# A change to a kernel

A Trainium2 kernel in raw Bass. Each change is traced through the code before it is run; then its result is given, and at the end why.

## The inputs

From the reference program:

~~~python
D_MODEL = 1024
BATCH = 1
SEQ = 512
DEPTH = 2
D_FF = 2816
MLSTM_HEADS = 4
MLSTM_HEAD_DIM = 64
MLSTM_WIDTH = MLSTM_HEADS * MLSTM_HEAD_DIM
MLSTM_CHUNK = 64
SSM_HEADS = 8
SSM_HEAD_DIM = 64
SSM_WIDTH = SSM_HEADS * SSM_HEAD_DIM
SSM_STATE = 128
SSM_GROUPS = 2
SSM_CONV = 4
SSM_CONV_DIM = SSM_WIDTH + 2 * SSM_GROUPS * SSM_STATE
SSM_CHUNK = 128
DIFF_HEADS = 4
DIFF_QK_DIM = 32
DIFF_V_DIM = 64
DIFF_WIDTH = DIFF_HEADS * DIFF_V_DIM
Q_BLOCK = 128
REL_BUCKETS = 32
REL_MAX_DIST = 128
D_MIX = MLSTM_WIDTH + SSM_WIDTH + DIFF_WIDTH
IN_SPLIT_SIZES = (MLSTM_WIDTH, MLSTM_WIDTH, MLSTM_WIDTH, MLSTM_WIDTH, MLSTM_HEADS, MLSTM_HEADS,
                  SSM_WIDTH, SSM_CONV_DIM, SSM_HEADS,
                  2 * DIFF_HEADS * DIFF_QK_DIM, 2 * DIFF_HEADS * DIFF_QK_DIM, DIFF_WIDTH)
D_IN = sum(IN_SPLIT_SIZES)
NORM_EPS = 1e-6
DEPTH_2 = 1
GRID_W = 64
CTX_LEN = 256
MIX_WIDTH = D_MODEL
DN_WIDTH = MIX_WIDTH // 2
DN_HEADS = 4
DN_HEAD_DIM = DN_WIDTH // DN_HEADS
def setup_inputs(seed=0):
    out = dict(first_inputs(seed))
    for name, value in second_inputs(seed + 1).items():
        if name != "x":
            out[name + "_2"] = value
    return out
def setup_inputs(seed=0):
    import zlib
    import numpy as np
    out = dict(_drawn_inputs(seed))
    spreads = {}
    factors = {'ssm_conv_b': 5.277,
     'ctx_2': 6.973,
     'c_ctx_2': 8.0,
     'b_mod_2': 8.0,
     'norm1_2': 8.0,
     'norm2_2': 8.0,
     'a_log_2': 3.73,
     'dn_norm_2': 8.0,
     'pool_scale_2': 4.297,
     'norm_f_2': 2.827}
    for name, (base, spread) in spreads.items():
        noise = np.random.default_rng([zlib.crc32(name.encode()), seed]).standard_normal(out[name].shape)
        drawn = base * np.exp(spread * noise) if base else spread * noise
        out[name] = __import__('jax').numpy.asarray(drawn.astype(out[name].dtype))
    for name, factor in factors.items():
        out[name] = (out[name] * factor).astype(out[name].dtype)
    return out
~~~

## The kernel

This version passes the check below. Parts that the changes do not touch are left out, as marked.

~~~python
import math
import numpy as np
import concourse.bass as bass
import concourse.mybir as mybir
from concourse.alu_op_type import AluOpType as ALU
F32 = mybir.dt.float32
FR = mybir.dt.float32r
U32 = mybir.dt.uint32
ACT = mybir.ActivationFunctionType
AX = mybir.AxisListType.X
T = 512
D = 1024
# ... lines 13 to 19 stand in the diff
SLOT = 2048
CONSTS = ["ident", "one", "b32", "GE", "GT", "LE", "LT", "NEGU", "I2"]
def const_arrays():
    p = np.arange(128)[:, None]
    j = np.arange(128)[None, :]
    c = {
        "ident": p == j, "one": np.ones((128, 128)), "b32": (p // 32 == j // 32) / 32.0,
        "GT": p > j, "LE": p <= j, "LT": p < j, "GE": p >= j,
        "NEGU": np.where(p <= j, 0.0, BIG), "I2": p % 64 == j % 64,
# ... lines 29 to 38 left out
    for g, w in enumerate((2, 4, 8, 16)):
# ... lines 40 to 58 left out
    out, at = {}, 0
# ... lines 60 to 63 left out
class Count:
    def __init__(self, nc, name, k):
        self.sem, self.n, self.value, self.k = nc.alloc_semaphore(name), 0, {}, k
    def tick(self, key, by=1):
        self.n += by
        assert self.value.setdefault(key, self.n) == self.n, key
        return self.sem, by
    def at(self, key):
        return self.sem, (self.value.get(key, 1) if self.k.counting else self.value[key])
# ... lines 73 to 75 left out
    def tick(self, key, by=1):
        return self.count.tick((self.name, key), by)
    def at(self, key):
        return self.count.at((self.name, key))
class Eng:
    def __init__(self, h):
        self.h, self.seen = h, {}
    def wait_ge(self, *points):
        for sem, v in points:
            if self.seen.get(sem.name, 0) < v:
                self.seen[sem.name] = v
                self.h.wait_ge(sem, v)
# ... lines 88 to 90 left out
class Ring:
    def __init__(self, k, name, slots, before=None):
        self.slots, self.count, self.released = slots, 0, {}
        self.landed = [k.count(f"{name}{i}") for i in range(len(slots))]
        self.before = before or {}
# ... lines 96 to 98 left out
    def place(self, n):
        return n % len(self.slots)
    def last(self, n):
        return n - len(self.slots)
    def free(self, e, n):
        i = self.place(n)
        if n >= len(self.slots):
            for c, key in self.released.get(self.last(n), ()):
                e.wait_ge(c.at(key))
        else:
            for c, key in self.before.get(i, ()):
                e.wait_ge(c.at(key))
    def load(self, e, n, src, w=SLOT):
        i = self.place(n)
        self.free(e, n)
        e.h.dma_start(self.slots[i][:, 0:w], src).then_inc(*self.landed[i].tick(n, 16))
    def at(self, n):
        return self.landed[self.place(n)].at(n)
    def slot(self, n, w=SLOT):
        return self.slots[self.place(n)][:, 0:w]
class Once(Ring):
    def __init__(self, k, name, slots, once, pairs):
        super().__init__(k, name, slots)
        self.both = {}
        self.wide = {a: k.at(k.where[slots[a][0].tensor.name] + slots[a][0].offset, 2 * SLOT) for a, b in pairs if self.joined(k, a, b)}
        self.turns = [i for p in pairs for i in p]
        assert sorted(self.turns + list(once)) == list(range(len(slots)))
    def joined(self, k, a, b):
        a, b = self.slots[a], self.slots[b]
        at = [k.where[x[0].tensor.name] + x[0].offset for x in (a, b)]
        return len(a) == len(b) == 1 and at[0] + SLOT == at[1]
    def place(self, n):
        m = n - len(self.slots)
        return n if m < 0 else self.turns[m % len(self.turns)]
    def last(self, n):
        m = n - len(self.slots)
        return self.turns[m] if m < len(self.turns) else n - len(self.turns)
    def load(self, e, n, src):
        i, c = self.place(n), 0
        self.free(e, n)
        for part in self.slots[i]:
            w = part.shape[1]
            e.h.dma_start(part, src[:, c:c + w]).then_inc(*self.landed[i].tick(n if c + w == SLOT else (n, c), 16))
            c += w
    def load_two(self, e, n, src):
        i = self.place(n)
        if n >= len(self.slots) and i in self.wide:
            self.free(e, n)
            self.free(e, n + 1)
            e.h.dma_start(self.wide[i], src).then_inc(*self.landed[i].tick(n, 16))
            self.both[n + 1] = n
        else:
            self.load(e, n, src[:, 0:SLOT])
            self.load(e, n + 1, src[:, SLOT:2 * SLOT])
    def at(self, n):
        n = self.both.get(n, n)
        return self.landed[self.place(n)].at(n)
    def chunk(self, n, c):
        if n >= len(self.slots):
            a = self.place(n & ~1)
            if a in self.wide:
                c += 4 * (n & 1)
                return self.wide[a][:, c * 512:c * 512 + 512]
        for part in self.slots[self.place(n)]:
# ... lines 163 to 187 left out
class Space:
    def __init__(self, *regions):
        self.regions, self.used = regions, [0] * len(regions)
    def get(self, n):
        n = (n + 7) // 8 * 8
        for i, r in enumerate(self.regions):
            if self.used[i] + n <= r.shape[1]:
                self.used[i] += n
                return r[:, self.used[i] - n:self.used[i]]
        raise MemoryError(n)
class Kernel:
# ... lines 199 to 205 stand in the diff
        self.ring = Ring(self, "w_landed", [al(SLOT) for _ in range(NSLOT)])
        self.kst = al(128 * len(CONSTS))
        self.K = {n: self.kst[:, i * 128:(i + 1) * 128] for i, n in enumerate(CONSTS)}
        self.CO = {n: i * 128 for i, n in enumerate(CONSTS)}
        self.sel = al(512)
        self.coff, cn = offsets(COLS)
        self.roff, rn = offsets(ROWS)
        self.cols, self.oms = al(cn), al(16)
        self.rowsf = al(max(rn, SLOT))
        self.rows = self.rowsf[:, 0:rn]
# ... lines 216 to 218 left out
        self.sw = v3(self.fr(al(1024)), 32)
        self.swh, self.swl = self.sw[:, :, 0:16], self.sw[:, :, 16:32]
        self.xT = v3(al(4096), 8)
        self.hTf = al(4096)
        self.hT = v3(self.hTf, 8)
        self.rstd = al(512)
        self.b4f = al(2048)
        self.bias4 = v3(self.b4f, 4)
        self.ctxS = v3(al(1024), 8)
        self.two = [al(512), al(512)]
# ... lines 229 to 234 stand in the diff
        self.hd = nc.dram_tensor("h_scratch", [T, D], F32)
        self.idd = nc.dram_tensor("idx_scratch", [1024], U32)
        self.vd = nc.dram_tensor("val_scratch", [1024], F32)
        self.Fd = nc.dram_tensor("F_scratch", [4, 128, 640], F32)
    def count(self, name):
        if name not in self.counts:
            self.counts[name] = Count(self.nc, name, self)
        return self.counts[name]
    def at(self, a, n, dt=F32):
        h = self.nc.alloc_sbuf_tensor_at(f"b{self.nbuf}", [128, n], dt, offset=MEM_AT + 4 * a)
        self.nbuf += 1
        self.where[h.name] = a
        return h[:, :]
    def al(self, n):
        if n >= 512:
# ... lines 250 to 256 stand in the diff
    def fr(self, ap):
        return self.at(self.where[ap.tensor.name] + ap.offset, ap.shape[1], FR)
    def parts(self, hi, lo, n=512):
        h, l = v3(self.fr(hi), 8), v3(self.fr(lo), 8)
        return lambda k: (h[:, k, 0:n], l[:, k, 0:n])
    def col(self, n, i=0, w=1):
        return self.cols[:, self.coff[n][0] + i:self.coff[n][0] + i + w]
    def row(self, n):
        return self.rows[:, self.roff[n][0]:self.roff[n][0] + self.roff[n][1]]
# ... lines 266 to 270 left out
class Stage:
    def __init__(self, k, kind, name):
        self.k, self.name = k, name
        self.P, self.S, self.V, self.G = (Part(k.count(f"{kind}_{n}"), name) for n in ("sums", "acts", "vecs", "pools"))
        self.ends = []
        self.two, self.nacc, self.rstd = k.two, k.nacc, k.rstd
        self.small_to = None
        self.lo = self.V
    def enter(self, e):
        for c, key in self.before.ends:
# ... lines 281 to 286 left out
    def __init__(self, kind, n, half, src, tag, nf=8):
        self.kind, self.n, self.half, self.src, self.tag, self.nf = kind, n, half, src, tag, nf
class Dense(Stage):
    after, presplit = None, False
# ... lines 291 to 294 left out
    def add(self, kind, src, w, tag, nf=8):
        n = self.k.ring.reserve(1)
        for half in range(2):
# ... lines 298 to 312 left out
    def load_sp(self, e, i):
        it = self.items[i]
        if it.half == 0:
            self.k.ring.load(e, it.n, *it.src)
    def views(self, i):
        it, u = self.items[i], (self.g0 + i) % 3
        slot = self.k.ring.slot(it.n, it.src[1])
# ... lines 320 to 328 left out
        it = self.items[i]
        return self.P.at(("sum", i + 1 if it.kind == "tok" and it.half == 0 else i))
    def split_act(self, e, i):
        hi, lo, src = self.views(i)
        e.wait_ge(self.k.ring.at(self.items[i].n))
# ... lines 334 to 339 left out
    def split_lo(self, e, i):
# ... lines 341 to 343 left out
        if self.items[i].half:
            self.k.ring.released[self.items[i].n] = [(self.lower(j), ("lo", j)) for j in (i - 1, i)]
# ... lines 346 to 360 left out
        half = self.items[i].half
# ... lines 362 to 407 left out
    def norm_act(self, e, bank, n):
        act(e, self.k.warm[:, 1:2], self.k.warm[:, 0:1], ACT.Sqrt)
        e.wait_ge(self.P.at("spread"))
        act(e, self.rstd[:, 0:n], bank[:, 0:n], ACT.Sqrt).then_inc(*self.S.tick("rstd"))
# ... lines 412 to 422 left out
    def scale_dve(self, e, n, src, dst, scale_col, shift_col=None, full=None, behind=()):
        r = self.rstd[:, 0:n]
        e.wait_ge(self.S.at("rstd"))
# ... lines 426 to 443 left out
    def small_pe(self, e, bank, w, n, src):
        W = self.k.sw[:, 8 * w:8 * w + 8, :]
# ... lines 446 to 469 left out
class Begin(Dense):
    def __init__(self, k):
        super().__init__(k, "begin", "start")
        self.items = []
        self.dma = {n: k.count(f"in_{n}") for n in ("cols", "k_const")}
        self.dx = [k.count(f"in_x{i}") for i in range(4)]
        self.ends = [(self.V, ("add", 7))]
# ... lines 477 to 480 left out
    def act(self, e):
        k, A, after = self.k, self.k.A, self.after
        e.h.dma_start(k.cols, A["cols"]).then_inc(*self.dma["cols"].tick(0, 16))
        for i in range(4):
            e.h.dma_start(k.xT[:, 2 * i:2 * i + 2, :], v3(A["xt"], 8)[:, 2 * i:2 * i + 2, :]).then_inc(*self.dx[i].tick(0, 16))
        e.h.dma_start(k.kst, A["k_const"]).then_inc(*self.dma["k_const"].tick(0, 16))
# ... lines 487 to 489 left out
        e.wait_ge(self.dma["cols"].at(0))
# ... lines 491 to 497 left out
    def dve(self, e):
        k, after = self.k, self.after
        e.h.memset(k.warm, 1.0).then_inc(*self.V.tick("warm"))
        after.split_dve(e, 0)
        e.wait_ge(self.dma["cols"].at(0))
# ... lines 503 to 509 left out
class Modulation(Stage):
    def __init__(self, k, host):
# ... lines 512 to 516 left out
        self.load = {}
        self.dma = {n: k.count(f"in_{n}") for n in ("k_oh", "rel_bias", "k_neg", "smallw", "rows", "F_out", "bias", "crow")}
        self.ends = [(self.V, "Ac"), (self.dma["F_out"], 0)]
    def consts(self, e):
        e.wait_ge(self.host.before.dma["k_const"].at(0), self.dma["rows"].at(0))
    def after_item(self, n):
        st = {5: [("begin", 0), ("small", 0)], 7: [("rel", 0)], 9: [("rel", 1), ("silu", 0)], 10: [("relout", 0)],
              72: [("MOD", 0)]}
        out = st.get(n, [])
        j, r = divmod(n - 11, 5)
        if 0 <= j < 12 and r < 4:
            if r % 2 == 0:
                self.load[2 * j + r // 2] = self.k.ring.reserve(1)
            out = out + [("mod", 4 * j + r)]
        return out
    def sp(self, e, name, i):
        k, A = self.k, self.k.A
        if name == "begin":
            for h in range(4):
                r = slice(32 * h, 32 * h + 32)
                e.h.dma_start(self.oh[r, :], A["k_oh"]).then_inc(*self.dma["k_oh"].tick(h - 3, 16))
                e.h.dma_start(self.rb[r, :], A["rel_bias"]).then_inc(*self.dma["rel_bias"].tick(h - 3, 16))
            e.h.dma_start(self.neg, A["k_neg"]).then_inc(*self.dma["k_neg"].tick(0, 16))
            e.h.dma_start(self.smw, A["smallw"]).then_inc(*self.dma["smallw"].tick(0, 16))
            e.h.dma_start(k.rows, A["rows"]).then_inc(*self.dma["rows"].tick(0, 16))
            e.h.dma_start(self.crow, A["crow"]).then_inc(*self.dma["crow"].tick(0, 16))
        elif name == "mod" and i % 2 == 0:
            self.k.ring.load(e, self.load[i // 2], self.k.A["wmod"][i // 2])
    def pe(self, e, name, i):
        k, B = self.k, self.k.bank
        if name == "rel":
            if i == 0:
                e.wait_ge(self.dma["k_oh"].at(0), self.dma["rel_bias"].at(0), self.host.S.at("rstd"))
# ... lines 550 to 558 left out
    def act(self, e, name, i):
        k, A = self.k, self.k.A
        if name == "small":
            e.wait_ge(self.dma["smallw"].at(0))
            e.h.copy(k.swh, v3(self.smw, 32)).then_inc(*self.S.tick("swh"))
        elif name == "silu":
            e.wait_ge(self.dma["crow"].at(0))
# ... lines 566 to 568 left out
    def dve(self, e, name, i):
# ... lines 570 to 579 left out
        elif name == "rel":
            c0, n = ((0, 512), (512, 128))[i]
            for h in range(4):
                e.wait_ge(self.P.at(("F", i, h)), self.dma["k_neg"].at(0))
# ... lines 584 to 588 left out
        elif name == "mod":
            n = self.load[i // 2]
            w = k.ring.slot(n)[:, 1024 * (i % 2):1024 * (i % 2) + 1024]
            e.wait_ge(k.ring.at(n), self.V.at("silu"))
# ... lines 593 to 598 left out
            if i % 2:
                k.ring.released[n] = [(self.V, ("mod", i, 1 if i < 16 else 0))]
# ... lines 601 to 610 left out
    def pool(self, e, name, i):
        k = self.k
        if name == "relout":
            e.wait_ge(self.V.at(("F", 1, 3)))
            e.h.dma_start(k.Fd.ap().rearrange("h p x -> p h x"), self.F).then_inc(*self.dma["F_out"].tick(0, 16))
            e.wait_ge(self.dma["F_out"].at(0))
            src = bass.AP(tensor=k.Fd, offset=127, ap=[[639, 128], [128 * 640, 4], [1, 512]])
            e.h.dma_start(k.bias4, src).then_inc(*self.dma["bias"].tick(0, 16))
# ... lines 619 to 685 left out
class Delta(Stage):
# ... lines 687 to 689 left out
    def __init__(self, k, name, nt, kT, Kt, Vt, qT, ab, O, groups, parts, al, host=None):
        super().__init__(k, "delta", name)
        self.ready, self.after = host is None, None
        self.nt, self.kT, self.Kt, self.Vt, self.qT, self.ab, self.O, self.host = nt, kT, Kt, Vt, qT, ab, O, host
        w8 = lambda: v3(k.al(8 * nt), nt)
        self.a, self.beta, self.x, self.e_, self.u, self.d = (w8() for _ in range(6))
        self.nb, self.eg, self.bt, self.tail, self.etot = (w8() for _ in range(5))
# ... lines 697 to 713 left out
        self.ends = [(self.V, (s, j, self.last)), (self.P, (s, j, "state")), (self.S, (s, j, "r")),
                     (self.G, (s, j, "mask"))]
# ... lines 716 to 754 left out
    def old(self, r, j):
# ... lines 756 to 759 left out
    def piece(self, step, j):
        return self.O[:, self.tile(step, j), (j % 4) * 128:(j % 4) * 128 + 128]
# ... lines 762 to 774 left out
    def half(self, j):
        return (0, 64) if j < 4 else (64, 0)
    def pe_step(self, e, name, r):
        k, P, S, V, G, K = self.k, self.P, self.S, self.V, self.G, self.k.K
# ... lines 779 to 781 left out
        if name == "cum":
            B = k.bank[7]
            if self.host:
                self.host.enter(e)
                e.wait_ge(self.host.S.at("rstd"))
# ... lines 787 to 795 left out
        for j in J if name not in self.SETUP else ():
            q = j % self.m
            B = self.B[q]
            if name == "ex":
                lam = K["LE"] if j < 4 else K["GE"]
                e.wait_ge((G if r and self.ready else V).at((s, j, "XB")))
                if r:
                    e.wait_ge(V.at((*self.old(r, j), "off")))
                else:
                    e.wait_ge(S.at("etot"))
                    if self.host is None and j < 4:
                        e.wait_ge(self.before.V.at(("pool", 3)), self.before.S.at(("mT", 3)))
                mm(e, B[:, 128:256], self.XB[q], lam).then_inc(*P.tick((s, j, "ex")))
            elif name == "kk":
                kh = self.kT[:, j % 4, self.cs(s, j)]
                e.wait_ge(S.at((s, j, "Ex")))
                if r:
                    e.wait_ge(V.at((*self.old(r, j), self.last)))
# ... lines 814 to 878 left out
        P, S, V = self.P, self.S, self.V
        R = (slice(0, 64), slice(64, 128))
        (L, M), (B, C) = ([x[j % self.m] for j in pair] for x in (self.LB, self.B))
        I, lo = self.AI[pair[0] % self.m // 2], 64 if lev < 4 else 128
# ... lines 883 to 899 left out
    def act_step(self, e, name, r):
        k, P, S, V = self.k, self.P, self.S, self.V
# ... lines 902 to 920 left out
        elif name == "cum":
            B = k.bank[7]
            e.wait_ge(P.at("cum"))
            act(e, self.eg, v3(B[:, 0:n8], nt), ACT.Exp).then_inc(*S.tick("eg"))
            act(e, self.tail, v3(B[:, n8:2 * n8], nt), ACT.Exp).then_inc(*S.tick("tail"))
            act(e, self.etot, v3(B[:, 2 * n8:3 * n8], nt), ACT.Exp).then_inc(*S.tick("etot"))
        for j in J if name not in self.SETUP else ():
# ... lines 928 to 932 left out
            elif name == "kk" and not self.ready:
# ... lines 934 to 936 left out
                if r:
                    e.wait_ge(P.at((*self.old(r, j), "state")))
# ... lines 939 to 963 left out
    def weights(self, e, r, j, part):
        K, s = self.k.K, self.rounds[r][0]
        if r:
            e.wait_ge(self.P.at((*self.old(r, j), "ex")))
        ts(e, self.XB[j % self.m], K["GT"] if j < 4 else K["LT"], self.sc(self.x, s, j), ALU.mult).then_inc(
            *part.tick((s, j, "XB")))
    def dve_step(self, e, name, r):
        k, P, S, V, G, K = self.k, self.P, self.S, self.V, self.G, self.k.K
# ... lines 972 to 1007 left out
        for j in J if name not in self.SETUP else ():
# ... lines 1009 to 1043 left out
            elif name == "Y" and not self.zero(s):
                e.wait_ge(P.at((s, j, "kS")))
                stt(e, self.R[q], B[:, 256:384], self.sc(self.eg, s, j), self.value(s, j), ALU.mult, ALU.subtract).then_inc(
                    *V.tick((s, j, "R")))
            elif name == "wu" and self.qT is not None:
                o = self.piece(s, j)
                e.wait_ge(S.at((s, j, "r")))
                stt(e, o, B[:, 384:512], self.sc(self.eg, s, j), o, ALU.mult, ALU.add).then_inc(*V.tick((s, j, "o1")))
# ... lines 1052 to 1064 left out
    def pool_step(self, e, name, r):
        k, S, G = self.k, self.S, self.G
# ... lines 1067 to 1086 left out
        elif name == "tr" and self.ready:
            h = self.HALVES[1]
            e.wait_ge(self.after.lower(r - 1).at(("lo", r - 1)) if r else self.after.G.at(("gate", 3)))
            for j in J:
                q = j % self.m
                e.wait_ge(self.V.at((s, j, "Q")))
                if r:
                    e.wait_ge(self.P.at((*self.old(r, j), "lev", 5)))
                tt(e, self.LB[q][h, 128:192], self.Q[q][h, h], k.K["I2"][h, 0:64], ALU.add).then_inc(*G.tick((s, j, "T", 0)))
        elif name == "lev0" and self.ready and self.kept(s):
            for j in J:
                q, c = j % self.m, slice((j % 4) * 128, (j % 4) * 128 + 128)
                K_ = self.Kt[:, self.tile(s, j), c]
                if r:
                    e.wait_ge(self.P.at((*self.old(r, j), "state")))
# ... lines 1102 to 1105 left out
class Context(Conv):
# ... lines 1107 to 1115 left out
        self.two, self.rstd = [al(256), al(256)], al(256)
# ... lines 1117 to 1121 left out
        self.dma = k.count("in_ctx")
        self.ends = [(self.V, "S0"), (self.S, ("turn", 3)), (self.P, ("turn", 3))]
# ... lines 1124 to 1148 left out
    def pe(self, e, name, i):
        k, P, S, V, B = self.k, self.P, self.S, self.V, self.k.bank
# ... lines 1151 to 1153 left out
        elif name == "small":
            e.wait_ge(self.host.S.at("rstd"))
# ... lines 1156 to 1176 left out
    def act(self, e, name, i):
        k, P, S, V, B = self.k, self.P, self.S, self.V, self.k.bank
        if name == "load":
            e.h.dma_start(self.cT, v3(k.A["ctxt"], 8)).then_inc(*self.dma.tick(0, 16))
# ... lines 1181 to 1196 left out
    def dve(self, e, name, i):
        k, P, S, V, B = self.k, self.P, self.S, self.V, self.k.bank
# ... lines 1199 to 1203 left out
        elif name == "scale":
            e.wait_ge(S.at("rstd"))
# ... lines 1206 to 1208 left out
            stt(e, t, self.cT[:, i, :], k.Ac[:, i:i + 1], self.rstd, ALU.mult, ALU.mult).then_inc(*V.tick(("unshifted", i)))
# ... lines 1210 to 1226 left out
class FFN(Dense):
# ... lines 1228 to 1254 left out
        self.ends = [(self.V, ("add", 7)), (self.P, ("sum", self.mine[-1]))]
# ... lines 1256 to 1269 left out
    def sp(self, e):
        for name, i in self.steps():
            if name == "sum":
                if i == 1 and self.before.name == "start":
                    e.wait_ge(self.before.dx[0].at(0))
# ... lines 1275 to 1309 left out
    def pre_act(self, e, k):
        e.wait_ge(self.before.x_there(k))
# ... lines 1312 to 1319 left out
    def pe(self, e):
        k, P, S, V = self.k, self.P, self.S, self.V
        for name, i in self.steps():
            if name == "guest":
                self.guest.pe(e, *i)
            elif name == "norm":
                if self.before.name == "start":
                    e.wait_ge(self.before.dma["k_const"].at(0))
                self.norm_pe(e, k.bank[7], 512, self.before.V.at(("add", 7)))
            elif name == "sum":
# ... lines 1330 to 1337 left out
                elif self.before.name[:3] == "ffn":
                    e.wait_ge(self.before.read(self.before.mine[n - 4]))
# ... lines 1340 to 1352 left out
        k, P, S, V = self.k, self.P, self.S, self.V
# ... lines 1354 to 1386 left out
    def dve(self, e):
        k, P, S, V = self.k, self.P, self.S, self.V
        self.enter(e)
        for name, i in self.steps():
# ... lines 1391 to 1403 left out
            elif name == "read" and tag[0] == "gate":
                f = tag[1]
                e.wait_ge(P.at(("sum", i)), S.at("rstd"))
                if f >= 2:
                    e.wait_ge(V.at(("silu", f - 2)))
                tt(e, self.g[f % 2], self.bank(i)[:, :], k.rstd, ALU.mult).then_inc(*V.tick(("g", f)))
            elif name == "read" and tag[0] == "up":
# ... lines 1411 to 1415 left out
                tt(e, t, t, k.rstd, ALU.mult).then_inc(*V.tick(("scaled", f)))
# ... lines 1417 to 1431 left out
class Mixer(Dense):
# ... lines 1433 to 1492 left out
        self.ends = [(self.V, ("add", 7)), (self.P, ("sum", len(self.items) - 1))]
# ... lines 1494 to 1506 left out
    def pre_act(self, e, c):
# ... lines 1508 to 1510 left out
        e.wait_ge(self.before.x_there(c))
# ... lines 1512 to 1525 left out
    def raw_read(self, e, i):
        e.wait_ge(self.P.at(("sum", i)), self.V.at("xzero"))
        tt(e, self.put(i), self.k.bank[self.bank(i)][:, :], self.k.rstd, ALU.mult).then_inc(*self.V.tick(("put", i, 0)))
# ... lines 1529 to 1568 left out
        for which, h in self.SSM.get(i, ()):
# ... lines 1570 to 1663 left out
        kind, blk, half = self.items[i].tag
# ... lines 1665 to 1691 left out
    def pe(self, e):
        k, P, S, V, G, K, B = self.k, self.P, self.S, self.V, self.G, self.k.K, self.k.bank
        for name, i in self.steps():
# ... lines 1695 to 1768 left out
            elif name == "mA":
                h, r0 = i, (i % 2) * 64
                qh, kh = self.qk[r0:r0 + 64, h // 2, :], self.qk[r0:r0 + 64, 2 + h // 2, :]
# ... lines 1772 to 1898 left out
    def wide(self, s):
# ... lines 1900 to 1905 left out
        half = self.items[i].half
# ... lines 1907 to 1921 left out
        k, P, S, V, B = self.k, self.P, self.S, self.V, self.k.bank
# ... lines 1923 to 1955 left out
        P, S, V, B = self.P, self.S, self.V, self.k.bank
# ... lines 1957 to 1974 left out
        P, S, V, B = self.P, self.S, self.V, self.k.bank
# ... lines 1976 to 1995 left out
    def act(self, e):
        k, P, S, V, G, B = self.k, self.P, self.S, self.V, self.G, self.k.bank
        self.enter(e)
        for name, i in self.steps():
# ... lines 2000 to 2148 left out
            elif name == "parts":
                e.wait_ge(P.at(("turn", {0: 1, 6: 7}.get(i, i))))
# ... lines 2151 to 2170 left out
    def dve(self, e):
        k, P, S, V, K, B, G = self.k, self.P, self.S, self.V, self.k.K, self.k.bank, self.G
        self.enter(e)
        for name, i in self.steps():
# ... lines 2175 to 2329 left out
            elif name == "sS":
                e.wait_ge(P.at(("sS", i)), S.at("wexp"))
                e.h.tensor_copy(self.St[:, 0, :], self.wide(0)).then_inc(*V.tick(("S", i, 1)))
                for t in (1, 2):
                    new, old = self.St[:, t, :], self.St[:, t - 1, :]
                    e.wait_ge(V.at(("S", i, t)))
                    tt(e, v3(new, 4), v3(old, 4), self.per_head(self.eT, t, i), ALU.mult).then_inc(*V.tick(("kept", i, t)))
                    e.wait_ge(V.at(("kept", i, t)))
                    tt(e, new, self.wide(t), new, ALU.add).then_inc(*V.tick(("S", i, t + 1)))
            elif name == "sI":
                e.wait_ge(P.at(("sI", i)), S.at("wexp"))
                for t in range(1, 4):
                    s = self.St[:, t - 1, :]
                    tt(e, v3(s, 4), v3(self.wide(t - 1), 4), self.per_head(self.eL, t, i), ALU.mult).then_inc(
# ... lines 2344 to 2375 left out
        V, S, l = self.V, self.S, self.l
# ... lines 2377 to 2383 left out
            e.h.tensor_reduce(ms, sq, AX, ALU.add).then_inc(*V.tick((which, "sum")))
# ... lines 2385 to 2399 left out
        k, V, G, S = self.k, self.V, self.G, self.S
# ... lines 2401 to 2458 left out
        k, S, V = self.k, self.S, self.V
# ... lines 2460 to 2467 left out
        S, V = self.S, self.V
# ... lines 2469 to 2472 left out
        k, P, S, V, B = self.k, self.P, self.S, self.V, self.k.bank
# ... lines 2474 to 2496 left out
class Mixer2(Conv):
# ... lines 2498 to 2504 left out
        self.gate, self.ab = v3(al(2048), 4), v3(al(64), 4)
# ... lines 2506 to 2508 left out
        self.utf, self.rawf = al(2048), al(2064)
# ... lines 2510 to 2520 left out
        self.dma, self.dma_inv = k.count("in_poolw"), k.count("in_inv")
# ... lines 2522 to 2530 left out
        self.ends = [(self.V, "O"), (self.S, ("mT", 3)), (self.P, ("pool", 3))]
# ... lines 2532 to 2541 left out
        for i, it in enumerate(self.items):
# ... lines 2543 to 2585 left out
        it = self.items[i]
        return self.P.at(("half", i + 1) if it.kind == "tok" and it.half == 0 else ("sum", i))
    def tok_pe(self, e, i, bank, src, ready):
        half = self.items[i].half
# ... lines 2590 to 2602 left out
        it = self.items[i]
        return 2 * it.tag[1] + it.half
    def tok_to(self, i):
        kind, blk, half = self.items[i].tag
# ... lines 2607 to 2611 left out
    def box_pe(self, e, g, bank, bx):
        wide = sorted(range(4), key=lambda t: self.reach(g, t).start - self.reach(g, t).stop)
        for part in (self.uhi4, self.ulo4):
            for t in wide:
                first = part is self.uhi4 and t == wide[0]
                c = slice(0, 512) if first else self.reach(g, t)
                p = mm(e, bank[:, c], part[:, t, g, :], bx[:, t, c], first, part is self.ulo4 and t == wide[3])
        return p
    def cut(self, i):
        _, blk, half = self.items[i].tag
        return slice(2 * half, 2 * half + 2), slice(2 * (blk % 2), 2 * (blk % 2) + 2)
    def box_act(self, e, g):
        e.wait_ge(self.k.ring.at(self.nbox + g))
        e.h.copy(self.bx[g], v3(self.k.ring.slot(self.nbox + g), 4)).then_inc(*self.S.tick(("bx", g)))
# ... lines 2626 to 2629 left out
    def pe(self, e):
        k, P, S, V, B = self.k, self.P, self.S, self.V, self.k.bank
        self.enter(e)
        for name, i in self.steps():
            if name == "norm":
                self.norm_pe(e, B[7], 512, self.before.V.at(("add", 7)))
            elif name == "sum" and i == 0:
                self.pair_pe(e)
            elif name == "sum" and i > 1:
# ... lines 2639 to 2644 left out
                else:
                    old = [j for j in range(i) if self.items[j].kind == "tok" and self.items[j].half == it.half]
                    if old:
                        e.wait_ge(V.at(("ulo", old[-1])) if self.items[old[-1]].tag[0] == "ut" else S.at(("tok", old[-1])))
# ... lines 2649 to 2661 left out
            elif name == "delta":
                e.wait_ge(V.at("small"))
                self.delta.pe_step(e, self.delta.SETUP[i], 0)
# ... lines 2665 to 2676 left out
            elif name == "box":
# ... lines 2678 to 2685 left out
                k.ring.released[n] = [(P, ("box", i))] + (self.delta.ends if i >= 2 else [])
            elif name == "pool":
                b = 2 * (i % 2) + 1
                e.wait_ge(S.at(("mT", i)), self.dma.at(0))
# ... lines 2690 to 2704 left out
    def act(self, e):
        k, P, S, V, B = self.k, self.P, self.S, self.V, self.k.bank
        self.enter(e)
        e.h.dma_start(self.poolw, k.A["poolw"]).then_inc(*self.dma.tick(0, 16))
        e.h.dma_start(k.b4f, k.A["k_inv"]).then_inc(*self.dma_inv.tick(0, 16))
        for name, i in self.steps():
# ... lines 2711 to 2718 left out
            elif name == "delta":
                self.delta.act_step(e, self.delta.SETUP[i], 0)
            elif name == "sum":
# ... lines 2722 to 2725 left out
                elif it.tag[0] == "gate":
# ... lines 2727 to 2738 left out
            elif name == "gate":
                e.wait_ge(S.at(("tok", self.last_gate - 1 + i // 2)), P.at("small_tr"))
                if i >= 2:
                    e.wait_ge(V.at(("gate", i - 2)))
                act(e, k.two[i % 2], self.gate[:, i, :], ACT.Tanh).then_inc(*S.tick(("gtanh", i)))
# ... lines 2744 to 2752 left out
    def dve(self, e):
        k, P, S, V, B = self.k, self.P, self.S, self.V, self.k.bank
# ... lines 2755 to 2757 left out
        for name, i in self.steps():
            if name == "split":
                self.split_dve(e, i)
            elif name == "norm":
                self.norm_dve(e, B[7], 512)
                self.split_dve(e, 2)
                e.wait_ge(S.at("rstd"))
                for c in range(9):
                    if c < 8:
                        if c > 1:
                            e.wait_ge(V.at(("h", c - 2)))
                        stt(e, k.two[c % 2], k.xT[:, c, :], k.A1[:, c:c + 1], k.rstd, ALU.mult, ALU.mult).then_inc(
# ... lines 2770 to 2779 left out
            elif name == "delta":
                e.wait_ge(V.at("small_tr"))
                self.delta.dve_step(e, self.delta.SETUP[i], 0)
# ... lines 2783 to 2789 left out
            elif name == "gate":
                t, g = k.two[i % 2], self.gate[:, i, :]
                e.wait_ge(S.at(("gtanh", i)))
                stt(e, g, t, 1.0, g, ALU.add, ALU.mult).then_inc(*V.tick(("gate", i)))
# ... lines 2794 to 2801 left out
            elif name == "O":
                e.wait_ge(P.at(("turn", 7)))
                e.h.memset(self.O.rearrange("p a b -> p (a b)"), 0.0).then_inc(*V.tick("O"))
                self.delta.dve_step(e, "first", 0)
# ... lines 2806 to 2811 left out
class MixerOut(Dense):
    def __init__(self, k, m, delta):
        super().__init__(k, "outb", "outb")
        self.m, self.nt, self.delta = m, 4, delta
        self.ms = k.oms
        at = k.where[m.O.tensor.name]
# ... lines 2818 to 2821 left out
        self.dma = k.count("in_router")
        tail = k.at(k.where[k.sw.tensor.name], 1024)
        cut = lambda a: [k.fr(a[:, 512 * i:512 * i + 512]) for i in range(a.shape[1] // 512)]
        self.ohi = (cut(k.hTf[:, 1024:2048]) + cut(k.hTf[:, 3072:4096]) + cut(k.hTf[:, 2048:3072]) +
                    cut(m.qkf[:, 2048:3072]))
        self.olo = cut(m.qkf[:, 0:2048]) + cut(k.hTf[:, 0:1024]) + cut(tail)
        self.units()
        self.items = []
        for blk in range(4):
            self.add("fm", k.A["wout2"][0, blk], SLOT, ("out", blk))
        self.number()
        self.ends = [(self.V, ("add", 7)), (self.P, ("sum", 7))]
# ... lines 2834 to 2841 left out
    def piece(self, c):
        return self.m.O[:, c // 4, 128 * (c % 4):128 * (c % 4) + 128]
    def final(self, c):
        t, h = c // 4, c % 4
        return self.delta.V.at((t, h, "out") if t >= 2 else (3 - t, 4 + h, "out"))
    def during(self, r, name):
        if r < 3:
            return {"ex": [("gate", 0)] if r == 0 else [], "wu": [("hi", r)], "state": [("lo", r)]}.get(name, [])
        return {"kk": [("square", 1)], "tr": [("square", 2)], "lev0": [("root", 1)], "lev5": [("scale", 1), ("pool", 0)],
                "Y": [("pool", 1)], "off": [("scale", 2)], "wu": [("pool", 2), ("pool", 3)]}.get(name, [])
# ... lines 2852 to 2874 left out
    def scale_piece(self, e, t):
        e.wait_ge(self.S.at(("root", 1 if t == 2 else t)), self.G.at(("gate", t)))
        for c in range(4 * t, 4 * t + 4):
            h = slice(128 * (c % 4), 128 * (c % 4) + 128)
            stt(e, self.piece(c), self.piece(c), self.ms[:, c:c + 1], self.m.gate[:, t, h], ALU.mult, ALU.mult).then_inc(
                *self.V.tick(("normed", c)))
    def early_act(self, e, name, i):
# ... lines 2882 to 2887 left out
        elif name == "pool":
            r = 2 if i < 2 else 3
            e.wait_ge(self.delta.P.at((r, self.delta.rounds[r][1][-1], "state" if i < 2 else "kS")))
# ... lines 2891 to 2896 left out
    def early_pool(self, e, name, i):
        if name == "gate":
            dn = v3(self.k.row("dn"), 1).to_broadcast([128, 4, 128])
            for t in range(4):
                g = v3(self.m.gate[:, t, :], 4)
                tt(e, g, g, dn, ALU.mult).then_inc(*self.G.tick(("gate", t)))
        elif name == "lo":
            self.split_pool(e, i)
        elif name == "pool":
            e.wait_ge(self.V.at(("normed", 11)), self.S.at(("yhi", 4 + i)))
            e.wait_ge(self.delta.G.at((3, self.delta.rounds[3][1][-1], "T", 0)))
# ... lines 2908 to 2919 left out
    def pe(self, e):
        k, P, S, V, B = self.k, self.P, self.S, self.V, self.k.bank
        for i in range(3):
            e.wait_ge(self.delta.V.at((3, 4 + i, "out")))
            if i == 2:
                self.enter(e)
                for c in range(4):
                    for t in range(4):
                        e.wait_ge(V.at(("normed", 4 * t + c)))
                        p = k.tr(e, B[c][:, t * 128:t * 128 + 128], self.m.O[:, t, c * 128:c * 128 + 128])
# ... lines 2930 to 2947 left out
    def act(self, e):
        k, P, S, V, B = self.k, self.P, self.S, self.V, self.k.bank
# ... lines 2950 to 2954 left out
        e.h.dma_start(self.wr, v3(k.A["smallw"][:, 384:512], 8)).then_inc(*self.dma.tick(0, 16))
# ... lines 2956 to 2967 left out
    def dve(self, e):
        k, P, S, V, B = self.k, self.P, self.S, self.V, self.k.bank
# ... lines 2970 to 2976 left out
        for i in range(8):
# ... lines 2978 to 2983 left out
            if i == 0:
                e.wait_ge(self.dma.at(0))
# ... lines 2986 to 2994 left out
class Experts(Dense):
    def __init__(self, k, m):
        super().__init__(k, "exp", "exp")
        al = k.al
        at = k.where[k.units.tensor.name]
        htf = k.at(at, 4096)
        self.ht, self.out = v3(htf, 4), v3(htf, 4)
# ... lines 3002 to 3008 left out
        assert k.top <= at + 6144
        k.reset(k.where[m.qkf.tensor.name])
        self.xe, self.xeT = al(1024), v3(al(1024), 8)
        later_a = al(2048)
        assert k.top <= k.where[m.gate.tensor.name]
        k.reset(k.where[m.gate.tensor.name])
        yef = al(2048)
        self.yhi, self.ylo = k.fr(yef[:, 0:1024]), k.fr(yef[:, 1024:2048])
        assert k.top <= k.where[m.O.tensor.name]
        k.reset(k.where[m.O.tensor.name])
        self.hid, self.hidT = al(1024), v3(al(1024), 8)
        later_b = al(2048)
        assert k.top <= k.where[m.utf.tensor.name]
        self.oh = [k.fr(x) for x in k.two]
        self.xt = [self.xe, later_a[:, 0:1024], later_b[:, 0:1024], later_b[:, 1024:2048]]
        self.rows = [later_a[:, 1024:1536], later_a[:, 1536:2048], k.two[0], self.iot]
        half = lambda a: [a[:, 0:SLOT], a[:, SLOT:2 * SLOT]]
# ... lines 3026 to 3064 stand in the diff
        for c in self.stored:
            e.wait_ge(c.at(0))
        yield
    def wide_pe(self, e, pr, m, bank, src, halves=(0, 1)):
        for kh in halves:
            n = 24 * pr + 4 * m + 2 * kh
            e.wait_ge(self.ring.at(n), self.ring.at(n + 1))
            for c in range(4):
                kk = kh * 4 + c
                for x in range(2):
                    p = mm(e, bank[64 * x:64 * x + 64, :], src[:, kk, 64 * x:64 * x + 64], self.ring.chunk(n + x, c), kk == 0, kk == 7)
            p.then_inc(*self.P.tick(("w", pr, m, kh)))
            for x in range(2):
                self.ring.released[n + x] = [(self.P, ("w", pr, m, kh))]
# ... lines 3079 to 3083 left out
    def xT_pe(self, e, pr):
        e.wait_ge(self.gat[pr].at(0))
# ... lines 3086 to 3090 left out
        P, V = self.P, self.V
# ... lines 3092 to 3119 left out
        S, V = self.S, self.V
# ... lines 3121 to 3132 left out
    def pe(self, e):
        k, P, S, V, B = self.k, self.P, self.S, self.V, self.k.bank
# ... lines 3135 to 3146 left out
        for src, rev, b, name in ((self.vals, self.rev[:, 64:128], 0, "vT"), (self.idxf, self.rev[:, 0:64], 2, "ixT")):
            e.wait_ge(S.at(("ht", 3)), V.at("idxf" if b else "rev"))
# ... lines 3149 to 3155 left out
        for pr in range(8):
# ... lines 3157 to 3191 left out
    def ht_pe(self, e, m):
        i, k0, x = m // 2, 4 * (m % 2), self.before
        if m >= 6:
            e.wait_ge(self.S.at(("ht", m - 6)))
        elif m > 2:
            e.wait_ge(self.V.at("logits"))
# ... lines 3198 to 3200 left out
        p.then_inc(*self.P.tick(("ht", m)))
    def act(self, e):
        k, P, S, V, B = self.k, self.P, self.S, self.V, self.k.bank
        self.enter(e)
        e.wait_ge(V.at("recip"))
        act(e, k.ms[:, 0:4], k.ms[:, 0:4], ACT.Sqrt).then_inc(*S.tick("rstd"))
# ... lines 3207 to 3209 left out
        for m in range(8):
            i, k0 = m // 2, 4 * (m % 2)
            e.wait_ge(P.at(("ht", m)), S.at("rstd"))
            act(e, self.ht[:, i, k0 * 128:k0 * 128 + 512], self.htbank(m)[:, :], ACT.Copy, scale=k.ms[:, i:i + 1]).then_inc(
                *S.tick(("ht", m)))
        for pr in range(8):
# ... lines 3216 to 3267 left out
        V = self.V
# ... lines 3269 to 3276 left out
        P, S, V, B = self.P, self.S, self.V, self.k.bank
# ... lines 3278 to 3305 left out
        P, V = self.P, self.V
# ... lines 3307 to 3320 left out
    def dve(self, e):
        k, P, S, V, B, lg, mx = self.k, self.P, self.S, self.V, self.k.bank, self.lg, self.mx
# ... lines 3323 to 3328 left out
        e.wait_ge(S.at("rstd"), self.before.P.at(("router", 7)), self.before.V.at("base"))
        for t in range(4):
            p = stt(e, lg[:, 2 * (t % 2) + t // 2, :], B[t][:, 0:16], r[:, t:t + 1], self.before.base, ALU.mult, ALU.add)
        p.then_inc(*V.tick("logits"))
        bc = mx.to_broadcast([128, 4, 16])
        e.wait_ge(V.at("logits"))
# ... lines 3335 to 3338 left out
        e.h.tensor_reduce(mx[:, :, 0], lg, AX, ALU.add).then_inc(*V.tick("sum"))
# ... lines 3340 to 3378 left out
        for pr in range(8):
# ... lines 3380 to 3401 left out
    def pool(self, e):
        k, P, V, G = self.k, self.P, self.V, self.G
# ... lines 3404 to 3410 left out
        e.wait_ge(self.dma["h"].at(3), V.at("ixT"))
        for pr in range(8):
            if pr:
                e.wait_ge(P.at(("xT", pr - 1, 1)))
            e.h.indirect_dma_start(self.xe, None, k.hd.ap(),
                                   bass.IndirectOffsetOnAxis(ap=self.ixT[:, pr:pr + 1], axis=0)).then_inc(
                *self.gat[pr].tick(0, 16))
        yield
def build(nc, A, out_x):
    k = Kernel(nc, A, out_x)
# ... lines 3421 to 3427 left out
    for s in stages:
        if s.name[:3] == "mix":
            s.bias_in = first.guest.dma["bias"]
    stages[2].raw_free = [(first.guest.dma["F_out"], 0)]
    stages[5].raw_free = stages[4].guest.ends
    m = Mixer2(k)
    n = k.ring.count
    space = Space(m.utf, m.rawf, *(k.ring.slots[i % 4] for i in (n + 2, n + 3)))
    stages += [m, Delta(k, "mixd", 4, m.kT, m.Kt, m.Vt, m.qT, m.ab, m.O, [(4, 5, 6, 7, 0, 1, 2, 3)], Space(k.hTf, k.b4f).get, space.get)]
    d = m.delta = stages[-1]
    d.qk = v4(m.qkf, 2, 4)
    d.after = MixerOut(k, m, d)
    stages += [d.after, Experts(k, m)]
    stages[-1].delta = d
    for a, b in zip(stages, stages[1:]):
        b.before = a
# ... lines 3444 to 3483 left out
def lay_out(i):
# ... lines 3485 to 3494 left out
    for j, (n, l) in enumerate(pairs):
# ... lines 3496 to 3509 left out
    for n, k in (("eg", "w_gate_2"), ("eu", "w_up_2"), ("ed", "w_down_2")):
# ... lines 3511 to 3540 left out
    rows["dtb2"] = f(i["dt_bias_2"])[0].reshape(8)
    rows["dn"] = f(i["dn_norm_2"])[0]
    o["cols"] = np.concatenate([cols[n] for n, _ in COLS], 1)
    o["rows"] = np.tile(np.concatenate([rows[n] for n, _ in ROWS])[None], (128, 1))
    o["rel_bias"] = f(i["rel_bias"])
    o["xt"] = k8(f(i["x"])[0].T)
    o["ctxt"] = k8(f(i["ctx_2"])[0].T)
    o["k_const"], o["k_oh"], o["k_neg"], o["k_box"], o["k_inv"] = const_arrays()
    return {n: np.ascontiguousarray(a) for n, a in o.items()}
# ... lines 3550 to 3556 stand in the diff
    out = nc.dram_tensor("out_x", (T, D), F32, kind="ExternalOutput").ap()
    build(nc, A, out)
    r = _run(nc, [arrays], core_ids=[0])
    return r.results[0]["out_x"].reshape(1, T, D)
~~~

## The check

Each version is built for the chip and then run in the instruction-level simulator with its race detector on. The run must end, and the outputs must be finite and agree with the reference within bounds. A version can fail by a data race, a semaphore race, a deadlock, NaN or inf, wrong values, a read of memory that it has not written, or a refusal by the build. The simulator fills memory that was never written with NaN and refuses most reads of bytes that still belong to an earlier tile. The race detector takes semaphore waits and drains, with what follows from them, as order. Queue order serves between TensorE's matmuls and transposes, except in the row-tile case below; on another engine it does not order a compute instruction's write after an earlier compute instruction's read, whatever the distance. It also counts as data races, when nothing orders them, two engines on one PSUM bank and 32-partition quadrant, reads included; two matmuls from different row tiles of one tiling mode into one bank and quadrant; and two Pool instructions in which different Q7 cores both read or both write the same 16 partitions, the cores being counted from each operand's start partition. A wait on an engine's compute instruction covers its earlier compute instructions. Most reads of SBUF or PSUM bytes last written under another tensor's name are refused, padding included.

## Change 1, to the kernel above

~~~diff
--- before.py
+++ after.py
@@ -13,7 +13,8 @@
 FF = 2816
 NF = FF // 128
 BIG = 1.0e30
-MEM_AT = 16512
+SCRATCH = 8192
+MEM_AT = SCRATCH + 128
 LINE = 64
 EPS = 1e-6
 NSLOT = 4
@@ -199,7 +200,7 @@
     def __init__(self, nc, A, out_x):
         self.nc, self.A, self.out_x, self.counting = nc, A, out_x, True
         self.counts, self.top, self.where, self.nbuf, self.unit_log = {}, 0, {}, 0, []
-        self.NM = 53000
+        self.NM = 53000 + SLOT
         self.memu = nc.alloc_sbuf_tensor_at("memu", [128, 192], U32, offset=MEM_AT + 4 * self.NM)
         self.bank = [nc.alloc_psum_tensor(f"ps{i}", [128, 512], F32) for i in range(8)]
         al = self.al
@@ -229,6 +230,7 @@
         self.nacc = self.rstd
         self.low = al(4096)
         self.units = al(3 * 2048)
+        self.early = self.at(self.NM - SLOT, SLOT)
         self.base = self.top
         self.w_hi, self.w_lo, self.w_used = self.count("w_hi"), self.count("w_lo"), self.count("w_used")
         self.dram = nc.dram_tensor
@@ -250,7 +252,7 @@
             self.top = (self.top + LINE - 1) // LINE * LINE
         a = self.top
         self.top += (n + 7) // 8 * 8
-        assert self.top <= self.NM, (self.top, self.NM)
+        assert self.top <= self.NM - SLOT, (self.top, self.NM)
         return self.at(a, n)
     def reset(self, to=None):
         self.top = self.base if to is None else to
@@ -3026,39 +3028,47 @@
         span = lambda a, n, skip=0: k.at(k.where[a.tensor.name] + skip, n)
         worn = span(m.poolw, SLOT)
         tables, states = span(k.kst, 1536, 256), span(k.ctxS, 1024)
-        self.slots = [[a] for a in (k.b4f, *half(k.low), m.utf, m.rawf[:, 0:SLOT], worn)] + [[tables, states[:, 512:1024]]] + [
-            [a] for a in (k.rowsf[:, 0:SLOT], yef, *k.ring.slots, *half(k.hTf), later_a, later_b, *half(htf))] + [
-            [span(k.sw, 1024), k.rstd, states[:, 0:512]]]
+        inner = span(m.O, SLOT)
+        self.slots = [[a] for a in (*half(k.low), m.utf, m.rawf[:, 0:SLOT])] + [
+            [tables, states[:, 512:1024]], [k.rowsf[:, 0:SLOT]], [inner], [span(k.sw, 1024), k.rstd, states[:, 0:512]]] + [
+            [a] for a in (*k.ring.slots, k.b4f, worn, *half(k.hTf), yef, later_a, *half(htf), later_b, k.early)]
         self.idx, self.ixT = k.memu[:, 0:64], k.memu[:, 64:72]
         self.dma = {n: k.count(f"d_{n}") for n in ("h",)}
         self.gat = [k.count(f"gather{i}") for i in range(8)]
-        self.ring = Once(k, "e_landed", self.slots, (8, 15, 16, 19),
-                         ((0, 5), (1, 2), (3, 4), (6, 7), (9, 10), (11, 12), (13, 14), (17, 18)))
-        assert sorted(self.ring.wide) == [1, 3, 9, 11, 13, 17]
+        self.ring = Once(k, "e_landed", self.slots, (6, 7, 16, 17, 20, 21),
+                         ((0, 1), (2, 3), (4, 5), (8, 9), (10, 11), (12, 13), (14, 15), (18, 19)))
+        assert sorted(self.ring.wide) == [0, 2, 8, 10, 14, 18]
         self.stored = [k.count(f"out_x{i}") for i in range(4)]
-    def wides(self):
-        return [("eg", 0), ("eu", 0), ("eg", 1), ("eu", 1), ("ed", 0), ("ed", 1)]
+    def weights(self, n):
+        pr, m, kh = n // 24, n % 24 // 4, n % 4 // 2
+        w, half = [("eg", 0), ("eu", 0), ("eg", 1), ("eu", 1), ("ed", 0), ("ed", 1)][m]
+        return self.k.A[w][4 * pr + 2 * half + kh]
+    def load_first(self, e, n):
+        x = n % 2
+        self.ring.load(e, n, self.weights(n)[:, x * SLOT:x * SLOT + SLOT])
     def sp(self, e):
         k = self.k
-        for i in range(7):
-            self.ring.before[i] = self.delta.ends
-        self.ring.before[7] = [(self.before.G, ("gate", 3))]
-        self.ring.before[8] = [(self.before.V, ("normed", 15))]
+        before, S = self.ring.before, self.S
+        for i in (0, 1, 2, 3, 4, 12, 13):
+            before[i] = self.delta.ends
+        before[5] = [(self.before.G, ("gate", 3))]
+        before[16] = [(self.before.V, ("normed", 15))]
         for i in range(4):
             old = [n for n in range(k.ring.count - 4, k.ring.count) if n % 4 == i][0]
-            self.ring.before[9 + i] = k.ring.released.get(old, ())
-        self.ring.before[13] = self.ring.before[14] = self.ring.before[15] = [(self.before.P, ("sum", 7))]
-        self.ring.before[16] = [(self.P, ("ht", 7))]
-        self.ring.before[17] = self.ring.before[18] = self.ring.before[19] = [(self.gat[0], 0)]
-        for pr in range(8):
-            for m, (w, half) in enumerate(self.wides()):
-                for kh in range(2):
-                    if (pr, m, kh) == (0, 4, 0):
-                        for i in range(4):
-                            e.wait_ge(self.S.at(("ht", 2 * i + 1)))
-                            e.h.dma_start(k.hd.ap()[i * 128:i * 128 + 128, :], self.ht[:, i, :]).then_inc(
-                                *self.dma["h"].tick(i, 16))
-                    self.ring.load_two(e, 24 * pr + 4 * m + 2 * kh, k.A[w][4 * pr + 2 * half + kh])
+            before[8 + i] = k.ring.released.get(old, ())
+        before[14] = before[15] = before[17] = [(self.before.P, ("sum", 7))]
+        before[7] = [(self.V, "logits")]
+        before[6] = before[20] = [(self.P, ("ht", 7))]
+        before[18] = before[19] = [(self.dma["h"], i) for i in range(4)]
+        for n in (21, 0, 1, 2, 3, 4, 5, 12, 13, 16, 8, 9, 10, 11, 14, 15, 17, 7):
+            self.load_first(e, n)
+        for i in range(4):
+            e.wait_ge(S.at(("ht", 2 * i + 1)))
+            e.h.dma_start(k.hd.ap()[i * 128:i * 128 + 128, :], self.ht[:, i, :]).then_inc(*self.dma["h"].tick(i, 16))
+        for n in (20, 6, 18, 19):
+            self.load_first(e, n)
+        for n in range(len(self.slots), 192, 2):
+            self.ring.load_two(e, n, self.weights(n))
         for i in range(4):
             e.wait_ge(self.S.at(("out", i)), self.V.at(("out", i)))
             e.h.dma_start(k.out_x[i * 128:(i + 1) * 128, :], self.out[:, i, :]).then_inc(*self.stored[i].tick(0, 16))
@@ -3550,7 +3560,7 @@
 def kernel(**inputs):
     import concourse.bacc as _bacc
     from concourse.bass_utils import run_bass_kernel_spmd as _run
-    nc = _bacc.Bacc("TRN2", target_bir_lowering=False, num_devices=1)
+    nc = _bacc.Bacc("TRN2", target_bir_lowering=False, num_devices=1, dynamic_dma_scratch_size=SCRATCH)
     arrays = {"in_" + n: a for n, a in lay_out(inputs).items()}
     A = {n[3:]: nc.dram_tensor(n, a.shape, mybir.dt.from_np(a.dtype), kind="ExternalInput").ap()
          for n, a in arrays.items()}
~~~

### Trace

1. The diff, in order.
- `SCRATCH = 8192` and `MEM_AT = SCRATCH + 128` replace 16512, so the SBUF base moves.
- `NM` becomes 55048 words, and `memu` hangs off it.
- `k.early` is a new 2048-word buffer at word `NM - SLOT`. `al` now asserts `top <= NM - SLOT`.
- `Experts.slots` is reordered from 20 to 22 entries, adding `inner` (over `m.O`) and `k.early`. The `once`, `pairs` and `wide` lists are renumbered.
- `wides` is replaced by `weights(n)` and `load_first`.
- `sp` gets new `before` gates, a new order for the first loads, and h stores placed after 18 of them. The remaining loads run by `load_two`.
- The builder gets `dynamic_dma_scratch_size=SCRATCH`.

2. Space in bytes. The new base is 8192 + 128 = 8320. `memu` starts at 8320 + 4*55048 = 228512 and holds 192*4 = 768 bytes, so it ends at 229280. The Trainium skill's SBUF page gives 224 KiB = 229376 active bytes per partition. The old start was 16512 + 212000 = 228512, the same place. `early` covers words 53000 to 55048, and `al` still stops at 53000. It overlaps nothing allocated through `al`.

3. Is an 8 KiB scratch enough for the Pool-issued DMAs? The printed ones are `F_out` (4*128 runs of 2560 bytes), the bias load (512 runs of 2048 bytes) and the eight indirect gathers of 128 rows. The base moved consistently with the scratch, leaving the same 128-byte margin. How the builder sizes the rings from this argument is not printed, and the Trainium skill does not give a count for this size. No printed line shows an overflow.

4. Slot numbering: 0,1 low; 2 utf; 3 raw; 4 [tables 1536, states 512]; 5 rowsf; 6 inner; 7 [sw 1024, rstd 512, states 512]; 8-11 `k.ring.slots`; 12 b4f; 13 worn; 14,15 hTf; 16 yef; 17 later_a; 18,19 htf; 20 later_b; 21 early. Once (6,7,16,17,20,21) plus 16 paired slots makes 22, so the sorted assert in `Once` holds.
   `joined`: (0,1), (2,3), (8,9), (10,11), (14,15), (18,19) are the adjacent pairs that were wide before. Slot 4 has two parts, so (4,5) is not wide. b4f and worn were not wide with their neighbours; (12,13) would need worn directly after b4f, but `ctxS` follows b4f. The list [0,2,8,10,14,18] matches.

5. Index walk. n=22: `place` has m=0, turn 0, slot 0; `last` is item 0. n=37: m=15, slot 19, last item 19. n=38: m=16, slot 0, last = 38-16 = 22. n=191: m=169, 169%16=9, slot 11, last 175. Even n always gives an even turn, so `n & ~1` in `chunk` is the first of a pair.
   `both[n+1]=n` still serves `at`. First-round items (n<22) take the parts branch of `chunk` and are loaded under those part names. Later wide items are written and read as `wide[a]`, so names agree.

6. `weights(n)`. `wide_pe` uses n = 24*pr + 4*m + 2*kh. n=22: pr 0, 22//4=5, kh = 2//2 = 1, giving ed half 1, kh 1. n=24: pr 1, m 0. n=191: pr 7, m = 23//4 = 5, kh 1, row 28+2+1=31. For odd n, `load_first` takes the second half. All of 0 to 21 appear: 18 in the first tuple, then 20, 6, 18, 19.

7. Gates, old against new. low, utf, raw, tables, b4f, worn: `delta.ends` both times (0-4, 12, 13). rowsf: gate 3. yef: normed 15. Ring slots: 8+i takes the released list of slot i. hTf and later_a: sum 7. later_b: ht 7. `early` has none, and nothing else owns those bytes. Every moved buffer keeps its gate except slots 7, 18 and 19; slot 6 is new.

8. Slots 18, 19: the gate was `gat[0]`, now the four `dma["h"]` completions. The bytes are `self.ht`, written by the acts of `("ht", m)` and read by the h stores. Each store waits S ht 2i+1, and full DMA completion covers its reads. `self.out` shares the bytes: the last item in slot 18 is 22+14+144 = 180, slot 19 has 181, which is pr 7, m 3, kh 0. This is before the down projection, so final outputs that need m 4 and 5 come after it.

9. Slot 7: does `logits` cover sw, rstd and the low half of `ctxS`? `MixerOut` reads `tail` (over sw) as `olo` in the PE sums. `logits` waits `before.P` router 7, which covers those sums, and `before.V` base. The states were read by `Delta`, earlier still. Are these bytes used in Experts after logits? The printed vectors use `k.ms`, `lg`, `mx`; the expert scratch is allocated in units, qkf, gate and O. Some Experts bodies are left out, but no printed line touches sw or rstd after logits.

10. Slot 6: `inner` covers O words 0-2047, which are also `hid` and `hidT`. Item 6 is pr 0, m 1, kh 1, x 0, the last stretch of up half 0. A product of gate and up needs P w(0,1,1), whose matmul reads item 6, so a `hid` write of that product is ordered. Whether the activation of gate half 0 passes through `hid` earlier is in left-out lines.
    Before the load: the gate is P ht 7. PE transposes of O and all ht matmuls precede it on PE; the normed DVE writes were awaited by those transposes. This is the same gate as the neighbouring later_b, which also lies in the O area.

11. Delayed once slots. Item 16 in yef is ed half 0, kh 0, read at w(0,4,0); `yhi`/`ylo` receive down results needing w(0,4,1). Items 17 in later_a and 20 in later_b are read at w(0,4,0) and w(0,5,0). `xt` and `rows` there are written in left-out lines; with `xe` among `xt`, the tile set can only be filled once the gathers are finished, late in the stage.

12. Deadlock? SP waits: delta.ends, gate 3, normed 15, ring releases, sum 7, logits, then ht. None of these needs an expert weight. PE's ht 3 onwards waits logits too, produced by DVE from router 7. Items 20, 6 wait ht 7; 18, 19 wait the h stores already issued. The gather waits dma h and ixT. n=22 waits release of item 0 (w 0,0,0), whose data landed early. No cycle.

13. Weighing: sizes, indices, names and gates agree. The riskiest new access is the load of item 6 into the `hid` bytes, closed before by `before[6] = ... ("ht", 7)` and after by w(0,1,1) feeding the product. What remains is unseen use of `hid`, later_b or sw, which would give a data race, and the smaller scratch. The forecast is a pass.

Verdict before the run: it passes the check (chance of passing: 77 in 100).

### Result

The version failed with a semaphore race.

~~~text
SemaphoreRace: SP (I-1108) waits for semaphore $161 d_h >= 16, which can be met by SP (I-1096) (incremented it to 16) and also by SP (I-1102) (incremented it to 64): on hardware the wait may pass after either.
~~~

## Trying a fix

The message says that the SP wait I-1108 for `d_h >= 16` can be met after store I-1096 or after store I-1102, which brings the count to 64. The four h stores all tick the one semaphore of `self.dma["h"]`, by 16 each: keys 0 to 3 stand for 16, 32, 48 and 64. SP issues all four without a wait on `d_h`, so their engines' increments can mix, and 16, 32 or 48 names no particular store. The change's line `before[18] = before[19] = [(self.dma["h"], i) for i in range(4)]` makes `Ring.free` wait for 16 first. A repair needs a count that only all four stores can reach: key 3, or 64, the count `pool` already waits for. Separate semaphores would also serve, but need more edits. The other printed new gates use no partial count of this semaphore.

~~~diff
--- before.py
+++ after.py
@@ -3060,5 +3060,5 @@
         before[7] = [(self.V, "logits")]
         before[6] = before[20] = [(self.P, ("ht", 7))]
-        before[18] = before[19] = [(self.dma["h"], i) for i in range(4)]
+        before[18] = before[19] = [(self.dma["h"], 3)]
         for n in (21, 0, 1, 2, 3, 4, 5, 12, 13, 16, 8, 9, 10, 11, 14, 15, 17, 7):
             self.load_first(e, n)
~~~

Four stores give 4*16 = 64, and nothing else printed ticks `d_h`, so the wait for 64 can pass only when every store has completed and its reads of `self.ht` are done. All four are issued before items 18 and 19, so no deadlock arises, and no semaphore or space is added. The remaining risk is a second fault that the first hid: left-out uses of the sw, `inner` or `later_b` bytes, or the halved scratch. A pass is more likely than not. Chance of passing: 77 in 100.

The patched version passed the check.

The run confirms that with the lone wait for 64 no semaphore race is reported, and no second fault shows; the patched version was not run on a chip. The patch only quiets the check: the load of item 18 already stood behind the wait for 64, and `Eng.seen` spares item 19 a second wait. It gives up no overlap and no part of the change.

## Why change 1 failed

The deciding rule, stated in the message: a wait must not be one that different increments can meet. For DMAs in flight on one semaphore, an increment that a wait does not count is safe only when it is ordered after the wait or after the counted ones, and the four h stores have neither order. The Trainium skill's DMA page agrees that DMAs in flight on one semaphore fill each other's counts.

Before the change the slots over `htf` were gated by `gat[0]`, and Pool waited for the full total before the gather. By the code a chip would not be harmed by the failing version, since the wait for the total still preceded the load.

The trace in hindsight. Step 8 went wrong. It says the gate is "now the four `dma["h"]` completions" and "full DMA completion covers its reads", but never turned the keys into counts or asked which stores can reach each one. The printed `tick(i, 16)` on a single `Count` and the store loop with only `("ht", 2 * i + 1)` waits between issues showed the fault. The existing Pool wait `self.dma["h"].at(3)` uses only the total, and the patched version now does the same.

Step 12 met the same waits and asked only about a cycle. Step 13 then summed up that the "gates agree" and named only unseen uses and the smaller scratch as what remained, so the partial counts of `d_h` were left out of the risks. Step 11 also overreached: no printed line shows that the tiles in `later_a` and `later_b` are filled only late in the stage. Its remark that `yhi` and `ylo` receive down results is likewise an inference. The counts in steps 2, 5 and 6 hold on recount.

To carry over. When a change adds waits on a semaphore that several DMAs in flight share, work out each wait's value and accept it only if every increment that it does not count is ordered after the wait or after the counted ones. For DMAs issued with no such order between them, as here, that leaves only the total of those issued before the wait. A smaller value then fails the race check even if a later wait for the total protects the data.
